# A change to a kernel

A Trainium2 kernel in raw Bass. Each change is traced through the code before it is run; then its result is given, and at the end why.

## The inputs

From the reference program:

~~~python
D_MODEL = 1024
BATCH = 1
SEQ = 256
DEPTH = 1
DEC_BATCH = 8
DEC_SEQ = 8
PAST_LEN = 2048
PAGE_SIZE = 128
D_MIX = D_MODEL
H_A = 4
DK_A = D_MIX // 2 // H_A
DV_A = D_MIX // 2 // H_A
H_B = 4
DV_B = D_MIX // 2 // H_B
DK_B = DV_B // 2
CONV_W = 4
CONV_CH = H_A * (2 * DK_A + DV_A)
CHUNK = 64
N_EXPERTS = 32
TOP_K = 4
D_FF = D_MODEL
SWIGLU_LIMIT = 7.0
SWIGLU_ALPHA = 1.702
MOE_BLOCK = 128
PLE_DIM = 256
EPS = 1e-6
NEG = -1e30
SPLITS = (CONV_CH, H_A * DV_A, H_A, H_A,
          H_B * DK_B, H_B * DK_B, H_B * DV_B, H_B * DV_B, H_B, H_B)
IN_W = sum(SPLITS)
kernel_name = "hymba_gdn_mlstm_moe_ple_step"
~~~

The reference program's inputs, by name, type and shape:

~~~text
x_prompt: float32 [1, 256, 1024]
x_sample: float32 [8, 8, 1024]
p_prompt: float32 [1, 1, 256, 256]
p_sample: float32 [1, 8, 8, 256]
state_conv: float32 [1, 8, 3, 1536]
state_gdn: float32 [1, 8, 4, 128, 128]
state_mlstm_c: float32 [1, 8, 4, 64, 128]
state_mlstm_n: float32 [1, 8, 4, 64]
state_mlstm_m: float32 [1, 8, 4]
norm_attn_g: float32 [1, 1024]
w_in: float32 [1, 1024, 3600]
conv_w: float32 [1, 4, 1536]
gdn_a_log: float32 [1, 4]
gdn_dt_bias: float32 [1, 4]
gdn_norm_g: float32 [1, 128]
mlstm_i_bias: float32 [1, 4]
mlstm_f_bias: float32 [1, 4]
mlstm_norm_g: float32 [1, 512]
w_out: float32 [1, 1024, 1024]
norm_moe_g: float32 [1, 1024]
router_w: float32 [1, 1024, 32]
router_b: float32 [1, 32]
expert_w_gu: float32 [1, 32, 1024, 2048]
expert_b_gu: float32 [1, 32, 2048]
expert_w_down: float32 [1, 32, 1024, 1024]
expert_b_down: float32 [1, 32, 1024]
norm_ple_g: float32 [1, 1024]
ple_gate_w: float32 [1, 1024, 1024]
ple_w: float32 [1, 256, 1024]
final_norm_g: float32 [1024]
~~~

## The kernel

This version passes the check below. Parts that the changes do not touch are left out, as marked.

~~~python
from contextlib import ExitStack
import concourse.bass as bass
from concourse import mybir
F32 = mybir.dt.float32
I32 = mybir.dt.int32
F32R = mybir.dt.float32r
ALU = mybir.AluOpType
ACT = mybir.ActivationFunctionType
AX = mybir.AxisListType.X
P = 128
D = 1024
KD = D // P
FF = 1024
H = 4
# ... lines 15 to 22 left out
ROWS = [128, 128, 64]
# ... lines 24 to 43 left out
def bc(ap, axis, n):
    v = ap.unsqueeze(axis)
    shape = list(v.shape)
    shape[axis] = n
    return v.to_broadcast(shape)
def build(nc, a, o):
    with ExitStack() as ctx:
# ... lines 51 to 53 left out
        def sem(name):
            if name not in sems:
                sems[name] = ctx.enter_context(nc.semaphore(name))
            return sems[name]
# ... lines 58 to 62 left out
        S = Sf[:, :].rearrange("p (s h v) -> p s h v", s=NSEQ, h=H)
# ... lines 64 to 66 left out
        ident = sb("ident", [P, P])
        ones = sb("ones", [P, P])
        upto = sb("upto", [P, P])
        upto_s = sb("upto_s", [64, 64])
        before = sb("before", [P, P])
# ... lines 72 to 93 left out
        igc = sb("igc", [P, 3, H])
        gcb = sb("gcb", [P, 3, 8])
# ... lines 96 to 122 left out
        MPREV, MCUM, MT, MNEW, DEN, RDEN, EINT, EMT, WL, FT = range(10)
        PB = [ctx.enter_context(nc.psum_tensor(f"bank{i}", [P, 512], F32)) for i in range(8)]
# ... lines 125 to 136 left out
        va = [take(H * (DK + 1)).rearrange("p (h v) -> p h v", h=H) for t in range(2)]
        assert at <= 4 * SLOTW
        at = 4 * SLOTW
        xcf = take(NCH * XC)
        xc = xcf.rearrange("p (c t) -> p c t", c=NCH)
        szo = take(8 * NTOK).rearrange("p (c t) -> p c t", c=8)
        lvl = take(7 * P).rearrange("p (l x) -> p l x", l=7)
        va.append(take(H * (DK + 1)).rearrange("p (h v) -> p h v", h=H))
        assert at <= NGU * SLOTW
        wbuf = [ring[:, (8 + 2 * i) * SLOTW:(10 + 2 * i) * SLOTW].rearrange("p (k n) -> p k n", k=KD) for i in range(2)]
        wo = ring[:, 8 * SLOTW:12 * SLOTW].rearrange("p (k n) -> p k n", k=KD)
        wple = ring[:, 8 * SLOTW:12 * SLOTW].rearrange("p (k n) -> p k n", k=KD)
        fgain = ring[:, 4 * SLOTW:4 * SLOTW + D]
        srow = ring[:, 10 * SLOTW:11 * SLOTW]
        xs = XS[:, :, :].rearrange("p t d -> p (t d)")
        vexp = [xs[0:64, 512 * i:512 * i + 512].rearrange("p (s v) -> p s v", s=4) for i in range(H)]
        crow = xcf[0:27, 0:NCH * P]
        scf = SC[:, :, :].rearrange("p b x -> p (b x)")
        vexp_m = [scf[0:64, 512 * i:512 * i + 512].rearrange("p (s v) -> p s v", s=4) for i in range(H)]
        def buf(i):
            return SC[:, i, :].rearrange("p (h x) -> p h x", h=H)
# ... lines 158 to 164 stand in the diff
        B_Y = [buf(6), xbuf[3], half(1, 0)]
        B_QK = [buf(7), buf(9), half(0, 1)]
        B_VB = [buf(8), buf(11), buf(13)]
        B_KBG = [None, buf(12), xbuf[4]]
        B_KD = [buf(10), buf(14), xbuf[5]]
        B_WT = [None, xbuf[0], None]
        strips = xcf[:, 0:3 * H * 280].rearrange("p (g c) -> p g c", c=280)
        def strip_rows(g):
            return strips[:, g:g + H, 24:280].rearrange("p h (s c) -> p h s c", c=32)[:, :, :, 0:LS]
        def strip(g, i):
            return strips[:, g, 24 + 32 * i - LS * (i % 4):56 + 32 * i - LS * (i % 4)]
# ... lines 176 to 185 stand in the diff
            return ap.rearrange("p h x -> p (h x)")
        B_TC = [paired(B_T[t])[:, 0:256].rearrange("p (h x) -> p h x", h=H) for t in range(2)]
        B_WC = [paired(B_T[t])[:, 256:512].rearrange("p (h x) -> p h x", h=H) for t in range(2)]
        B_YC = [paired(B_Y[t])[:, 0:256].rearrange("p (h x) -> p h x", h=H) for t in range(2)]
        HALF = [slice(0, 64), slice(64, 128)]
        identc = lvl[:, 6, 0:64]
        def proj_bank(j):
            return 4 + j % 4 if j < NCH else 6 + j % 2 if j < 19 else (2 if j % 2 else 6) if j < LATE else 0 if j == LATE else 2
        e_at = 0
        def etake(n):
            nonlocal e_at
            e_at += n
            assert e_at <= 15 * 512
            return scf[:, e_at - n:e_at]
        SEL = etake(3 * SL).rearrange("p (t s) -> p t s", t=3)
        SELG = etake(3 * P).rearrange("p (t h s) -> p t h s", t=3, h=2)
        SELT = etake(3 * P)
        xrow = etake(512)
        xg = etake(512).rearrange("p (j h s) -> p j h s", j=4, h=2)
        hS = etake(FF)
# ... lines 206 to 252 left out
        C_BANK = [4, 0, 3]
# ... lines 254 to 264 left out
        LAST_ORDER = (2, 0, 1)
        Y_ORDER = (0, 2, 1)
        Y_BANKS = [(5, 6), (3, 4), (2, 7)]
        ROUTED = {"larg": 1, "member": 2, "gates": 3, "half": 4, "tables": 5}
        TURNED = {"pT_ps": 1, "pos_ps": 2, "half_ps": 3, "half_xg": 4, "gT_ps": 5}
        TAKEN = {"pT": 1, "lexp": 2, "half": 3, "gT": 4}
        block = ctx.enter_context(nc.Block())
        @block.sync
        def _(sp):
# ... lines 274 to 277 left out
            for g, (_, c0) in enumerate(GROUPS):
# ... lines 279 to 287 left out
                if g == 0:
                    sp.dma_start(w16[:, :, 0:8], w_in[:, :, C_AB:C_AB + 8]).then_inc(sem("small_in"), 16)
                    sp.dma_start(w16[:, :, 8:16], w_in[:, :, C_IF:C_IF + 8]).then_inc(sem("small_in"), 16)
                    for i, name in enumerate(["gdn_a_log", "gdn_dt_bias", "mlstm_i_bias", "mlstm_f_bias"]):
                        sp.dma_start(bc16[:, 4 * i:4 * i + 4], a[name].to_broadcast([P, 4])).then_inc(sem("small_in"), 16)
                if g == 1:
# ... lines 294 to 296 left out
                    for s in range(NSEQ):
                        sp.dma_start(ms[LS * s:LS * s + LS, 2, MPREV, :], a["state_mlstm_m"][0, s:s + 1, :].to_broadcast([LS, H]))\
# ... lines 299 to 306 left out
                    sp.dma_start(rbias[:, :], a["router_b"].to_broadcast([P, NE])).then_inc(sem("moe_in"), 16)
# ... lines 308 to 322 left out
            sp.dma_start(o["m_p"][0], ms[0:1, 1, MNEW, :]).then_inc(sem("out"), 16)
# ... lines 324 to 344 left out
            sp.dma_start(o["m_s"][0], ms[0:LS * NSEQ:LS, 2, MNEW, :]).then_inc(sem("out"), 16)
# ... lines 346 to 374 left out
            sp.dma_start(fgain, a["final_norm_g"].rearrange("(o d) -> o d", o=1).to_broadcast([P, D])).then_inc(sem("fgain_in"), 16)
# ... lines 376 to 386 left out
        def _(pool):
            n = [0]
            def link(ins):
                n[0] += 1
                ins.then_inc(sem("pool_chain"), 1)
                pool.wait_ge(sem("pool_chain"), n[0])
# ... lines 393 to 397 left out
            fill(ident[:], 0.0)
            keep(ident[:], [[-1, P]], 0, 1, 1.0, ALU.not_equal)
            fill(nst[:], 1.0)
            nc.gpsimd.memset(ones[:], 1.0).then_inc(sem("consts"), 1)
# ... lines 402 to 410 left out
            fill(gcb[:], 0.0)
# ... lines 412 to 415 left out
            def rsqrt(ready, count, done, out, in_):
# ... lines 417 to 419 left out
                nc.gpsimd.tensor_tensor(out, in_, e.to_broadcast(sh), ALU.pow).then_inc(sem(done), 1)
# ... lines 421 to 459 left out
            link(nc.gpsimd.tensor_tensor(identc, ident[:, 0:64], ident[:, 64:128], ALU.add))
# ... lines 461 to 488 left out
        def _(pe):
            mm = nc.tensor.matmul
            turn = nc.tensor.transpose
            def bank(b, R, h, w):
                return PB[b][0:R, h * P:h * P + w]
            pe.wait_ge(sem("consts"), CONSTS["consts0"])
            def turn_state_rows():
                pe.wait_ge(sem("rows_in"), 16 * 2)
                for c in range(NCH):
                    turn(PB[1][:, 24 * c:24 * c + 24], srow[0:24, c * P:c * P + P], ident[0:24, 0:24])
            def turn_bias_rows():
                for c in range(16):
                    last = turn(PB[2][:, NE * c:NE * c + NE], srow[32:64, spread(c, 4)], ident[32:64, 32:64])
                last.then_inc(sem("rows_used"), 1)
            def turn_x(t):
                R = ROWS[t]
                pe.wait_ge(sem("xs"), t + 1)
                for hb in range(2):
# ... lines 507 to 509 left out
                    for k in range(4):
                        c = 4 * hb + k
                        last = turn(PB[4 + i % 2][:, k * P:k * P + R], XS[0:R, t, c * P:c * P + P], ident[0:R, 0:R])
                    last.then_inc(sem("xsT"), 1)
            def turn_rows_x(t, banks, added=None):
                R = ROWS[t]
                for hb in range(2):
                    if added is not None:
                        pe.wait_ge(sem("x1"), added + hb)
                    for k in range(4):
                        c = 4 * hb + k
                        last = turn(PB[banks[hb]][:, k * P:k * P + R], X[0:R, t, c * P:c * P + P], ident[0:R, 0:R])
# ... lines 522 to 524 left out
            turn(PB[0][:, 0:77], prow[:, :], ident[0:77, 0:77]).then_inc(sem("pcolT"), 1)
# ... lines 526 to 565 left out
            def norm_pair(p):
                if p == 0:
                    pe.wait_ge(sem("rows_out"), 2)
                for i in (2 * p, 2 * p + 1):
# ... lines 570 to 572 left out
                    mm(PB[1 + i % 2][:, 0:NTOK], ones[:], SC[:, 4 + i % 2, 0:NTOK], start=True, stop=True).then_inc(sem("nrm"), 1)
# ... lines 574 to 582 left out
            pe.wait_ge(sem("consts"), CONSTS["consts2"])
            for t in range(3):
                R = ROWS[t]
                mm(PB[0][0:R, 8 * t:8 * t + 8], upto[:] if t < 2 else upto_s[:], gl8[0:R, t, :], start=True, stop=True)
                mm(PB[0][0:R, 32 + 8 * t:40 + 8 * t], ones[:] if t < 2 else seg_s[:], gl8[0:R, t, :], start=True, stop=True)
            mm(PB[0][:, 64:128], ones[0:64, :], glx[:].rearrange("p s g -> p (s g)"), start=True, stop=True)\
                .then_inc(sem("cum"), 1)
            fill(2 * KD)
            norm_pair(0)
            fill(2 * KD)
            norm_pair(1)
            fill(2 * KD)
            norm_pair(2)
            fill(2 * KD)
            norm_pair(3)
            fill(2 * KD)
            pe.wait_ge(sem("cnew"), 1)
            pe.wait_ge(sem("proj_out"), NCH)
            for c in range(NCH):
                turn(bank(3 + c // 4, 27, c % 4, P), SC[:, 14, 27 * c:27 * c + 27], ident[:]).then_inc(sem("cnewT"), 1)
            fill(KD)
# ... lines 604 to 611 stand in the diff
                for h in range(H):
                    last = mm(bank(2, R, h, R), qkv[:, 4 + h, tk], qkv[:, h, tk], start=True, stop=True)
                last.then_inc(sem("kqv_ps"), 1)
                for h in range(H):
                    last = turn(bank(3, R, h, P), qkv[:, 4 + h, tk], ident[:])
                last.then_inc(sem("kqv_ps"), 1)
                for h in range(H):
                    last = turn(bank(4, R, h, P), qkv[:, 8 + h, tk], ident[:])
                last.then_inc(sem("kqv_ps"), 1)
            def turn_decay(t):
                R = ROWS[t]
                pe.wait_ge(sem("P1"), t + 1)
                for h in range(H):
                    last = turn(bank(5, R, h, R), B_P1[t][0:R, h, 0:R], ident[0:R, 0:R])
                last.then_inc(sem("A_ps"), 1)
            def halves(b, c0, lhs, rhs):
                for h in range(H):
                    for p in HALF:
                        last = mm(PB[b][p, c0 + 64 * h:c0 + 64 * h + 64], lhs(h, p), rhs(h, p), start=True, stop=True, skip_group_check=True)
                return last
            def invert_y(t, l, b):
# ... lines 633 to 635 left out
                                  start=True, stop=True, skip_group_check=True)
                elif l == 0:
                    last = halves(b, 0, lambda h, p: B_A[t][p, h, p], lambda h, p: ident[p, p])
                else:
                    last = halves(b, 0, lambda h, p: B_A[t][p, h, p], lambda h, p: B_WC[t][p, h, :])
                last.then_inc(sem("Y_ps"), 1)
            def invert_tw(t, l, b):
                if l == LH + 1:
                    for h in range(H):
                        last = mm(PB[b][0:64, 64 * h:64 * h + 64], B_TC[t][0:64, h, :], B_YC[t][0:64, h, :],
                                  start=True, stop=True, skip_group_check=True)
                elif l == 0:
                    last = halves(b, 0, lambda h, p: B_YC[t][p, h, :], lambda h, p: ident[p, p])
                else:
                    halves(b, 0, lambda h, p: B_YC[t][p, h, :], lambda h, p: B_TC[t][p, h, :])
                    last = halves(b, 256, lambda h, p: B_TC[t][p, h, :], lambda h, p: B_YC[t][p, h, :])
                last.then_inc(sem("TW_ps"), 1)
            def sample_step(n):
                tk = slice(256, 320)
                def out(j, h):
                    return PB[7][0:64, 256 * j + 64 * h:256 * j + 64 * h + 64]
# ... lines 657 to 664 stand in the diff
                    for h in range(H):
                        turn(out(0, h), B_P1[2][0:64, h, :], ident[0:64, 0:64])
                    for h in range(H):
                        last = mm(out(1, h), qkv[:, 4 + h, tk], qkv[:, h, tk], start=True, stop=True)
                elif n in (3, 4):
                    for h in range(H):
                        last = turn(bank(7, 64, h, P), qkv[:, (4 if n == 3 else 8) + h, tk], ident[:])
                else:
                    l, second = divmod(n - 5, 2)
                    for h in range(H):
                        Tl = ident[0:64, 0:64] if l == 0 else B_T[2][0:64, h, :]
                        if not second:
                            last = mm(out(0, h), B_A[2][0:64, h, :], ident[0:64, 0:64] if l == 0 else B_W[2][0:64, h, :],
                                      start=True, stop=True)
                        else:
                            if l < 2:
                                last = mm(out(0, h), B_Y[2][0:64, h, :], Tl, start=True, stop=True)
                            if l > 0:
                                last = mm(out(1, h), Tl, B_Y[2][0:64, h, :], start=True, stop=True)
                last.then_inc(sem("inv2_ps"), 1)
            pe.wait_ge(sem("cum_out"), 1)
# ... lines 686 to 733 left out
            def gdn_u(t):
# ... lines 735 to 740 left out
                if t > 0:
                    for h in range(H):
                        last = mm(bank(2, P, h, R), B_KBG[t][0:R, h, :], B_W[t][0:R, h, 0:R], start=True, stop=True)
                    last.then_inc(sem("wT_ps"), 1)
            def gdn_state_prompt():
                pe.wait_ge(sem("wT"), 1)
                pe.wait_ge(sem("Sp_done"), 1)
                for h in range(H):
                    mm(bank(1, P, h, P), B_WT[1][:, h, :], Sp[:, h, :], start=False, stop=True, skip_group_check=True)
                for h in range(H):
                    last = mm(bank(3, P, h, P), qkv[:, h, P:2 * P], Sp[:, h, :], start=True, stop=True)
# ... lines 752 to 765 left out
            def gdn_o(t):
                R = ROWS[t]
                pe.wait_ge(sem("vnew"), t + 1)
                for h in range(H):
                    last = mm(bank(2, R, h, P), B_QK[t][0:R, h, 0:R], B_VN[t][0:R, h, :], start=True, stop=True)
                last.then_inc(sem("o_ps"), 1)
                if t < 2:
                    if t == 1:
                        pe.wait_ge(sem("old_q"), 1)
                    for h in range(H):
                        last = mm(bank(3, P, h, P), B_KD[t][0:R, h, :], B_VN[t][0:R, h, :], start=True, stop=True)
                    last.then_inc(sem("dS_ps"), 1)
            def gdn_state_update(h):
                pe.wait_ge(sem("vx"), h + 1)
                if h == 1:
                    pe.wait_ge(sem("nums"), 3)
                if h > 1:
                    pe.wait_ge(sem("Ss_done"), h - 1)
                for n in range(2):
                    last = mm(PB[S_BANKS[h][n]][:, :], B_KD[2][32 * n:32 * n + 32, h, :], vexp[h][32 * n:32 * n + 32, :, :],
                              start=True, stop=True)
                last.then_inc(sem("dS_ps"), 1)
            def gdn_turn(t):
                R = ROWS[t]
                pe.wait_ge(sem("on"), t + 1)
                for h in range(H):
                    last = turn(bank(1 if t < 2 else 3, P, h, R), B_ON[t][0:R, h, :], ident[0:R, 0:R])
# ... lines 793 to 800 stand in the diff
                for q in range(2):
                    last = turn(bank(6, R, q, P), kp[:, q, tk], ident[:])
                last.then_inc(sem("kb_ps"), 1)
            def m_old_state_sample():
                pe.wait_ge(sem("C_in"), 32)
                pe.wait_ge(sem("strips"), 2)
                pe.wait_ge(sem("wT"), 2)
                for q in range(2):
                    for j in range(4):
                        for hh in range(2):
                            for g in range(2):
                                i = 4 * g + j
                                last = mm(PB[1][64 * hh + 32 * g:64 * hh + 32 * g + 32, 129 * q:129 * q + 129],
                                          strip(2 * H + 2 * q + hh, i), Cs[:, i, q, :], start=(j == 0), stop=(j == 3),
                                          skip_group_check=True)
                last.then_inc(sem("qC_ps"), 1)
            def m_last_max(t):
                pe.wait_ge(sem("mt"), t + 1)
                mm(PB[7][0:ROWS[t], 0:H], lastr[:] if t < 2 else lastr_s[:], ms[0:ROWS[t], t, MT, :], start=True, stop=True)\
                    .then_inc(sem("mnew_ps"), 1)
            def m_turn_scores(t):
                R = ROWS[t]
                pe.wait_ge(sem("s"), t + 1)
                for h in range(H):
                    last = turn(bank(5, R, h, R), M_S[0:R, h, 0:R], ident[0:R, 0:R])
                last.then_inc(sem("sT_ps"), 1)
            def m_num(t):
# ... lines 828 to 830 left out
                for h in range(H):
                    last = mm(PB[4 + 3 * (h // 2)][0:R, 129 * (h % 2):129 * (h % 2) + 129], M_ST[0:R, h, 0:R], va[t][0:R, h, :],
                              start=True, stop=True)
                last.then_inc(sem("num_ps"), 1)
            def m_old_state(t):
                pe.wait_ge(sem("kw"), t + 1)
# ... lines 837 to 841 left out
            def m_update(t):
                pe.wait_ge(sem("nums"), t + 1)
                for q in range(2):
                    for hh in range(2):
                        last = mm(PB[4][:, 129 * q:129 * q + 129], M_KW[:, 2 * q + hh, :], va[t][:, 2 * q + hh, :],
                                  start=(hh == 0), stop=(hh == 1))
                last.then_inc(sem("dC_ps"), 1)
            def m_forget_sample():
                pe.wait_ge(sem("fx"), 1)
                mm(PB[6][:, 0:NSEQ * H], ones[0:64, :], fx[:].rearrange("p s h -> p (s h)"), start=True, stop=True)\
                    .then_inc(sem("ft_ps"), 1)
            def m_update_sample(q, hh):
                pe.wait_ge(sem("vx"), H + q + 1)
                pe.wait_ge(sem("Ss_done"), 3 + q)
                for n in range(2):
                    last = mm(PB[CS_BANKS[q][n]][:, :], M_KW[32 * n:32 * n + 32, 2 * q + hh, :], vexp_m[2 * q + hh][32 * n:32 * n + 32, :, :],
# ... lines 858 to 860 left out
            def m_sums_sample():
                for i in range(4):
                    last = mm(PB[3][:, NTOK + NSEQ * (i // 2):NTOK + NSEQ * (i // 2) + NSEQ], M_KW[0:64, i, :], inds[:, :],
                              start=(i % 2 == 0), stop=(i % 2 == 1), skip_group_check=True)
                last.then_inc(sem("dC_ps"), 1)
            def m_turn(t):
                R = ROWS[t]
                pe.wait_ge(sem("hn"), t + 1)
                for h in range(H):
                    last = turn(bank(7, P, h, R), M_ON[t][0:R, h, :], ident[0:R, 0:R])
# ... lines 871 to 932 left out
            for t in range(3):
                R = ROWS[t]
                for k in range(2):
                    last = turn(PB[PT_BANKS[k]][:, OFF[t]:OFF[t] + R], ptk[0:R, t, P * k:P * k + P], ident[0:R, 0:R])
# ... lines 937 to 977 left out
            mm(PB[6][:, POS + NE:POS + 4 * NE], ones[:, :], bc(mem[:, 0, :], 1, 3), start=True, stop=False, skip_group_check=True)
            mm(PB[6][:, POS:POS + NE], before[:, :], mem[:, 0, :], start=False, stop=True, skip_group_check=True)
            mm(PB[6][:, POS + NE:POS + 2 * NE], before[:, :], mem[:, 1, :], start=False, stop=True, skip_group_check=True)
            mm(PB[6][:, POS + 2 * NE:POS + 4 * NE], ones[:, :], bc(mem[:, 1, :], 1, 2), start=False, stop=False, skip_group_check=True)
            mm(PB[6][:, POS + 2 * NE:POS + 3 * NE], before[0:64, :], mem[0:64, 2, :], start=False, stop=True, skip_group_check=True)
            mm(PB[6][:, POS + 3 * NE:POS + 4 * NE], ones[0:64, :], mem[0:64, 2, :], start=False, stop=True, skip_group_check=True)\
# ... lines 984 to 995 left out
            def turn_rows(b):
                pe.wait_ge(sem("xrow"), b + 1)
                for j in range(4):
                    last = turn(PB[7][:, P * j:P * j + P], xrow[:, spread(j, 2)], ident[:, :])
                last.then_inc(sem("xg_ps"), 1)
            def turn_select(b, bank):
                pe.wait_ge(sem("selg"), b + 1)
                for t in range(3):
                    last = turn(PB[bank][:, P * t:P * t + P], SELG[:, t, :, :].rearrange("p h s -> p (h s)"), ident[:, :])
# ... lines 1005 to 1011 left out
            def turn_half(i):
                if i:
                    pe.wait_ge(sem("xrow"), 1)
                else:
                    pe.wait_ge(sem("taken"), TAKEN["half"])
                for j in (2 * i, 2 * i + 1):
                    last = turn(PB[2 if i else 7][:, P * j:P * j + P], xrow[:, spread(j, 2)], ident[:, :])
# ... lines 1019 to 1073 left out
            def turn_hidden(b):
# ... lines 1075 to 1077 left out
                for m in range(KD):
                    last = turn(PB[2 + m // 4][:, P * (m % 4):P * (m % 4) + P], hS[:, spread(m, 4)], ident[:, :])
# ... lines 1080 to 1084 left out
            def turn_gates():
                pe.wait_ge(sem("gate4"), 1)
                turn(PB[2][0:2 * NSEQ, NTOK:NTOK + P], nrow[:, :, :].rearrange("p s q -> p (s q)"), ident[:])
                for t in range(3):
                    last = turn(PB[2][:, OFF[t]:OFF[t] + ROWS[t]], gate4[0:ROWS[t], t, :, :].rearrange("p g e -> p (g e)"), ident[0:ROWS[t], 0:ROWS[t]])
# ... lines 1090 to 1114 left out
            pe.wait_ge(sem("routed"), ROUTED["half"])
# ... lines 1116 to 1208 left out
        def _(act):
            A = nc.scalar.activation
            n = [0]
            def link(ins):
                n[0] += 1
                ins.then_inc(sem("act_chain"), 1)
                act.wait_ge(sem("act_chain"), n[0])
# ... lines 1216 to 1225 left out
            link(A(XS[:, 0, 0:1], ones[:, 0:1], ACT.Square))
# ... lines 1227 to 1242 left out
            A(z8[:].rearrange("p t g -> p (t g)"), z8[:].rearrange("p t g -> p (t g)"), ACT.Ln, bias=ones[:, 0:1])\
# ... lines 1244 to 1293 left out
            def decay(t):
                R = ROWS[t]
                act.wait_ge(sem("edarg"), t + 1)
                A(B_ED[t][0:R, :, 0:R], B_ED[t][0:R, :, 0:R], ACT.Exp).then_inc(sem("ed"), 1)
            for j in range(LATE):
                if j == 18:
                    act.wait_ge(sem("rows_stored"), 32)
                if 18 <= j <= 21:
                    ins = A(strips[:, 3 * (j - 18):3 * (j - 17), :].rearrange("p g c -> p (g c)"), ones[:, 0:1].to_broadcast([P, 3 * 280]),
# ... lines 1303 to 1331 left out
            def ps(b, R, w):
                return PB[b][0:R, :].rearrange("p (h x) -> p h x", h=H)[:, :, 0:w]
            def take_weights(t):
                act.wait_ge(sem("wT_ps"), t)
                if t == 1:
                    A(B_WT[1][:, :, :], ps(2, P, P), ACT.Copy, scale=-1.0).then_inc(sem("wT"), 1)
                else:
                    A(strip_rows(H), ps(2, P, 64).rearrange("p h (s i) -> p h s i", i=LS), ACT.Copy, scale=-1.0).then_inc(sem("wT"), 1)
            def take_values(t):
# ... lines 1341 to 1345 left out
                src = ps(1, R, P) if t < 2 else PB[3][64:128, :].rearrange("p (h x) -> p h x", h=H)
                A(B_VN[t][0:R, :, :], src, ACT.Copy).then_inc(sem("vnew"), 1)
            def take_scores(t):
                R = ROWS[t]
                act.wait_ge(sem("sT_ps"), t + 1)
                A(M_ST[0:R, :, 0:R], ps(5, R, R), ACT.Copy).then_inc(sem("sT"), 1)
            def decay_scores(t):
# ... lines 1353 to 1355 left out
                A(M_P[0:R, :, 0:R], M_P[0:R, :, 0:R], ACT.Exp).then_inc(sem("pexp"), 1)
# ... lines 1357 to 1363 left out
            A(Sp, ps(3, P, P), ACT.Copy).then_inc(sem("Sp_done"), 1)
# ... lines 1365 to 1421 left out
            def take_select(b, bank):
                act.wait_ge(sem("selT_ps"), b + 1)
                A(SELT, PB[bank][:, 0:3 * P], ACT.Copy).then_inc(sem("selT"), 1)
# ... lines 1425 to 1491 left out
        def _(dve):
            V = nc.vector
            n = [0]
            def link(ins):
                n[0] += 1
                ins.then_inc(sem("dve_chain"), 1)
                dve.wait_ge(sem("dve_chain"), n[0])
            def tell(ins, name, by=1):
                ins.then_inc(sem(name), by)
# ... lines 1501 to 1522 left out
            tell(V.tensor_reduce(stack[:, :], ident[:, :].rearrange("p (g e) -> p e g", g=4), AX, ALU.add), "g16_part")
# ... lines 1524 to 1537 left out
            V.tensor_tensor(igc[:, :, :], g16[:, :, 8:12], bc(bc16[:, 8:12], 1, 3), ALU.add)
# ... lines 1539 to 1558 left out
            for i in range(12):
                if i == 2:
                    dve.wait_ge(sem("cum"), 1)
                    for dst, c in ((gcb, 0), (gto, 32)):
# ... lines 1563 to 1565 left out
                    V.tensor_copy(ex[:, :, 0:4], gcb[:, :, 0:4])
                    V.tensor_tensor(ex[:, :, 4:8], gto[:, :, 0:4], gcb[:, :, 0:4], ALU.subtract)
                    V.tensor_tensor(igc[:, :, :], igc[:, :, :], gcb[:, :, 4:8], ALU.subtract)
                    tell(V.tensor_copy(ex[:, :, 8:12], gto[:, :, 0:4]), "exarg")
                if i in (7, 9, 11):
                    unit_length((i - 7) // 2)
                ch = (4 + i) if i < 4 else (i - 4 if i < 8 else i)
                dve.wait_ge(sem("proj_out"), i + 1)
                if i >= 2:
                    dve.wait_ge(sem("silu"), i - 1)
                acc = scf[:, 512 * (i % 2):512 * (i % 2) + L]
                for w in range(CW):
                    tap = pcol[:, 24 + 12 * w + ch:25 + 12 * w + ch]
                    if w == 0:
                        ins = V.tensor_scalar(acc, xc[:, ch, 0:L], tap, None, ALU.mult)
                    else:
                        ins = V.scalar_tensor_tensor(acc, xc[:, ch, w:w + L], tap, acc, ALU.mult, ALU.add)
                    if w < CW - 1:
                        link(ins)
                tell(ins, "conv")
            new = SC[:, 14, 0:27 * NCH].rearrange("p (c r) -> p c r", c=NCH)
            V.tensor_copy(new[:, :, 0:3], xc[:, :, TP:TP + 3])
            tell(V.tensor_copy(new[:, :, 3:27].rearrange("p c (s w) -> p c s w", w=3),
                               xc[:, :, XCW:XC].rearrange("p c (s x) -> p c s x", s=NSEQ)[:, :, :, LS:XCS]), "cnew")
            unit_length(3)
            dve.wait_ge(sem("expx"), 2)
# ... lines 1592 to 1606 stand in the diff
                link(V.tensor_tensor(B_ED[t][0:R, :, 0:R], Rps, bc(gcb[0:R, t, 0:4], 2, R), ALU.subtract))
                tell(V.tensor_tensor(B_ED[t][0:R, :, 0:R], B_ED[t][0:R, :, 0:R], bc(nU, 1, H), ALU.add), "edarg")
                dve.wait_ge(sem("kqv_ps"), 4 * t + 3)
                if t > 0:
                    V.tensor_tensor(B_KBG[t][0:R, :, :], ps(3, P), bc(kco[0:R, t, :], 2, P), ALU.mult)
                V.tensor_tensor(B_KD[t][0:R, :, :], ps(3, P), bc(ex[0:R, t, 4:8], 2, P), ALU.mult)
                dve.wait_ge(sem("kqv_ps"), 4 * t + 4)
                V.tensor_tensor(B_VB[t][0:R, :, :], ps(4, P), bc(beta[0:R, t, :], 2, P), ALU.mult)
                dve.wait_ge(sem("ed"), t + 1)
                dve.wait_ge(sem("kqv_ps"), 4 * t + 1)
# ... lines 1617 to 1625 stand in the diff
                return PB[b][p, 256 * j:256 * j + 256].rearrange("p (h x) -> p h x", h=H)
            def invert_y(t, l, n, b):
                dve.wait_ge(sem("Y_ps"), n)
                if l == LH + 1:
                    tell(V.tensor_copy(B_YC[t][0:64, :, :], half_bank(b, 0, HALF[0])), "Y")
                else:
                    tell(V.tensor_tensor(B_YC[t], half_bank(b, 0), bc(lvl[:, l, 0:64], 1, H), ALU.mult), "Y")
            def invert_tw(t, l, n, b):
                if l == 0:
                    dve.wait_ge(sem("Y"), n)
                    V.tensor_tensor(B_WC[t], bc(identc, 1, H), B_YC[t], ALU.subtract)
                dve.wait_ge(sem("TW_ps"), n)
                if l == LH + 1:
                    tell(V.tensor_scalar(B_W[t][0:64, :, 64:128], half_bank(b, 0, HALF[0]), -1.0, None, ALU.mult), "TW")
                    return
                ins = V.tensor_tensor(B_TC[t], bc(identc, 1, H) if l == 0 else B_TC[t], half_bank(b, 0), ALU.subtract)
                if l == LH:
                    for p in HALF:
                        ins = V.tensor_tensor(B_W[t][p, :, p], B_WC[t][p, :, :], half_bank(b, 1, p), ALU.subtract)
                elif l > 0:
                    ins = V.tensor_tensor(B_WC[t], B_WC[t], half_bank(b, 1), ALU.subtract)
                tell(ins, "TW")
            def sample_step(step):
# ... lines 1649 to 1651 left out
                if step == 1:
                    link(V.tensor_tensor(B_ED[2][0:64, :, :], z[0], bc(gcb[0:64, 2, 0:4], 2, 64), ALU.subtract))
                    tell(V.tensor_tensor(B_ED[2][0:64, :, :], B_ED[2][0:64, :, :], bc(negU_s[:], 1, H), ALU.add), "edarg")
                    dve.wait_ge(sem("ed"), 3)
                    link(V.tensor_tensor(B_P1[2][0:64, :, :], z[1], B_ED[2][0:64, :, :], ALU.mult))
                    ins = V.tensor_tensor(B_P1[2][0:64, :, :], B_P1[2][0:64, :, :], bc(before[0:64, 0:64], 1, H), ALU.mult)
                elif step == 2:
                    V.tensor_tensor(B_QK[2][0:64, :, :], z[1], B_ED[2][0:64, :, :], ALU.mult)
                    ins = V.tensor_tensor(B_A[2][0:64, :, :], z[0], bc(beta[0:64, 2, :], 2, 64), ALU.mult)
                elif step == 3:
                    V.tensor_tensor(B_KBG[2][0:64, :, :], wide, bc(kco[0:64, 2, :], 2, P), ALU.mult)
                    ins = V.tensor_tensor(B_KD[2][0:64, :, :], wide, bc(ex[0:64, 2, 4:8], 2, P), ALU.mult)
                elif step == 4:
                    ins = V.tensor_tensor(B_VB[2][0:64, :, :], wide, bc(beta[0:64, 2, :], 2, P), ALU.mult)
                else:
                    l, second = divmod(step - 5, 2)
                    if not second:
                        ins = V.tensor_tensor(B_Y[2][0:64, :, :], z[0], bc(lvl[0:64, l, 0:64], 1, H), ALU.mult)
                    else:
                        old = [bc(ident[0:64, 0:64], 1, H)] * 2 if l == 0 else [B_T[2][0:64, :, :], B_W[2][0:64, :, :]]
                        if l < 2:
                            V.tensor_tensor(B_T[2][0:64, :, :], old[0], z[0], ALU.subtract)
                        ins = V.tensor_tensor(B_W[2][0:64, :, :], old[1], B_Y[2][0:64, :, :] if l == 0 else z[1], ALU.subtract)
# ... lines 1675 to 1681 stand in the diff
                if l < 5:
                    sample_step(2 * l + 1)
                for t in range(2):
                    invert_tw(t, l, 2 * l + t + 1, 3 * t + 1)
                if l < 5:
                    sample_step(2 * l + 2)
            def ps(b, R, w):
                return PB[b][0:R, :].rearrange("p (h x) -> p h x", h=H)[:, :, 0:w]
            def mv(t, i):
                return ms[0:ROWS[t], t, i, :]
            def moments(t, i, src):
                R = ROWS[t]
                link(V.tensor_tensor(SQ[0:R, :, :], src, src, ALU.mult))
                link(V.tensor_reduce(st[0:R, t, i, :], SQ[0:R, :, :], AX, ALU.add))
                tell(V.tensor_scalar(st[0:R, t, i, :], st[0:R, t, i, :], 1.0 / DK, EPS, ALU.mult, ALU.add), "hms")
            def normed(t, i, src, out, name):
                R = ROWS[t]
                dve.wait_ge(sem("hrs"), 2 * t + i + 1)
                tell(V.tensor_tensor(out[0:R, :, :], src[0:R, :, :], bc(ms[0:R, t, 10 + i, :], 2, DK), ALU.mult), name)
            def mix(t, i, b):
                R = ROWS[t]
# ... lines 1703 to 1707 left out
                tell(V.tensor_tensor(xT[:, 4 * i:4 * i + 4, tk], ps(b, P, R), szo[:, 4 * i:4 * i + 4, tk], ALU.mult), "mix")
            def gdn_old(t):
                R = ROWS[t]
                dve.wait_ge(sem("wqS_ps"), t)
                link(V.tensor_tensor(B_O[t][0:R, :, :], ps(3, R, P), bc(ex[0:R, t, 0:4], 2, P), ALU.mult))
                V.nop().then_inc(sem("old_q"), 1)
            def gdn_out(t):
                R = ROWS[t]
                dve.wait_ge(sem("o_ps"), t + 1)
                if t == 0:
                    link(V.tensor_copy(B_O[t][0:R, :, :], ps(2, R, P)))
                else:
                    link(V.tensor_tensor(B_O[t][0:R, :, :], B_O[t][0:R, :, :], ps(2, R, P), ALU.add))
            def gdn_state(t):
                dve.wait_ge(sem("Sp_done"), 1)
                link(V.tensor_tensor(Sp, Sp, bc(ex[:, 1, 8:12], 2, DK), ALU.mult))
                dve.wait_ge(sem("dS_ps"), 2)
                tell(V.tensor_tensor(Sp, Sp, ps(3, P, P), ALU.add), "Sp_done")
            def gdn_spread(h):
                tell(V.tensor_tensor(vexp[h][:, :, :], bc(B_VN[2][0:64, h, :], 1, 4), bc(inds4[:, :], 2, DK), ALU.mult), "vx")
            def gdn_add(h):
                dve.wait_ge(sem("decayed"), h + 1)
# ... lines 1730 to 1740 stand in the diff
                R = ROWS[t]
                nL = negL[:] if t < 2 else negL_s[:]
                dve.wait_ge(sem("C_ps"), t + 1)
                Cps = PB[C_BANK[t]][0:R, 0:4 * R].rearrange("p (h x) -> p h x", h=H)
                link(V.tensor_tensor(M_P[0:R, :, 0:R], Cps, bc(nL, 1, H), ALU.add))
                link(V.tensor_reduce(mv(t, MCUM), M_P[0:R, :, 0:R], AX, ALU.max))
                link(V.tensor_tensor(mv(t, MCUM), mv(t, MCUM), mv(t, MPREV), ALU.max))
                tell(V.tensor_tensor(mv(t, MT), gcb[0:R, t, 4:8], mv(t, MCUM), ALU.add), "mt")
                V.tensor_tensor(M_P[0:R, :, 0:R], M_P[0:R, :, 0:R], bc(mv(t, MCUM), 2, R), ALU.subtract)
                link(V.tensor_tensor(mv(t, EINT), mv(t, MPREV), mv(t, MCUM), ALU.subtract))
                dve.wait_ge(sem("mt"), t + 1)
                tell(V.tensor_scalar(mv(t, EMT), mv(t, MT), -1.0, None, ALU.mult), "marg")
            def m_scores(t):
                R = ROWS[t]
                dve.wait_ge(sem("pexp"), t + 1)
                dve.wait_ge(sem("qkb_ps"), t + 1)
                tell(V.tensor_tensor(M_S[0:R, :, 0:R], ps(5, R, R), M_P[0:R, :, 0:R], ALU.mult), "s")
            def m_weights(t):
                R = ROWS[t]
                dve.wait_ge(sem("mnew_ps"), t + 1)
                tell(V.tensor_copy(mv(t, MNEW), PB[7][0:R, 0:H]), "mnew")
                dve.wait_ge(sem("mnew"), t + 1)
                V.tensor_tensor(mv(t, WL), igc[0:R, t, :], mv(t, MNEW), ALU.subtract)
                link(V.tensor_tensor(mv(t, FT), mv(t, MPREV), mv(t, MNEW), ALU.subtract))
                tell(V.tensor_tensor(ms[0:R, t, WL:FT + 1, :], ms[0:R, t, WL:FT + 1, :], bc(gto[0:R, t, 4:8], 1, 2), ALU.add), "warg")
            def m_keys(t):
                R = ROWS[t]
                if t == 0:
                    link(V.memset(M_KW[:, :, :], 0.0))
                dve.wait_ge(sem("wexp"), t + 1)
                dve.wait_ge(sem("kb_ps"), t + 1)
                for hh in range(2):
                    ins = V.tensor_tensor(M_KW[0:R, hh::2, 64 * hh:64 * hh + 64],
                                          PB[6][0:R, 0:256].rearrange("p (q x) -> p q x", q=2)[:, :, 64 * hh:64 * hh + 64],
                                          bc(ms[0:R, t, WL, hh::2], 2, DQ), ALU.mult)
                tell(ins, "kw")
            def m_out(t):
# ... lines 1778 to 1800 left out
                link(V.scalar_tensor_tensor(mv(t, DEN), M_NUM[0:R, :, DK], -1.0, M_NUM[0:R, :, DK], ALU.mult, ALU.max))
                link(V.tensor_tensor(mv(t, DEN), mv(t, DEN), mv(t, EMT), ALU.max))
                link(V.reciprocal(mv(t, RDEN), mv(t, DEN)))
                link(V.tensor_tensor(M_N[0:R, :, :], M_NUM[0:R, :, 0:DK], bc(mv(t, RDEN), 2, DK), ALU.mult))
                moments(t, 1, M_N[0:R, :, :])
            def m_state(t):
                src = PB[4][:, 0:258].rearrange("p (q v) -> p q v", q=2)
                V.tensor_copy(ftp[0:64, 0, :], ms[0:64, 1, FT, 0::2])
                link(V.tensor_copy(ftp[64:128, 0, :], ms[64:128, 1, FT, 1::2]))
                dve.wait_ge(sem("Cp_done"), 1)
                link(V.tensor_tensor(Cp, Cp, bc(ftp[:, 0, :], 2, DK + 1), ALU.mult))
                dve.wait_ge(sem("dC_ps"), 2)
                tell(V.tensor_tensor(Cp, Cp, src, ALU.add), "Cp_done")
            def m_spread(q):
                for hh in range(2):
                    ins = V.tensor_tensor(vexp_m[2 * q + hh][:, :, :], bc(va[2][0:64, 2 * q + hh, 0:DK], 1, 4), bc(inds4[:, :], 2, DK), ALU.mult)
                tell(ins, "vx")
            def m_add(q):
                dve.wait_ge(sem("decayed"), H + q + 1)
                dve.wait_ge(sem("dC_ps"), 3 + q)
                for n in range(2):
                    ins = V.tensor_tensor(Cs[:, 4 * n:4 * n + 4, q, 0:DK], Cs[:, 4 * n:4 * n + 4, q, 0:DK],
                                          PB[CS_BANKS[q][n]][:, :].rearrange("p (s v) -> p s v", s=4), ALU.add)
                tell(ins, "Cs_done")
            def m_add_sums():
                dve.wait_ge(sem("decayed"), H + 2)
# ... lines 1827 to 1833 stand in the diff
            moments(0, 0, B_O[0][:, :, :])
# ... lines 1835 to 1841 stand in the diff
            normed(0, 1, M_N, M_ON[0], "hn")
            m_max(1)
            mix(0, 1, 7)
            gdn_old(1)
            m_scores(1)
            gdn_out(1)
            moments(1, 0, B_O[1][:, :, :])
            m_weights(1)
# ... lines 1850 to 1856 stand in the diff
            m_state(1)
            normed(1, 1, M_N, M_ON[1], "hn")
            m_max(2)
            mix(1, 1, 7)
            m_scores(2)
            m_weights(2)
            m_keys(2)
            tell(V.tensor_tensor(fx[:, :, :], bc(ms[0:64, 2, FT, :], 1, NSEQ), bc(lasts[:, :], 2, H), ALU.mult), "fx")
            gdn_old(2)
            gdn_out(2)
            moments(2, 0, B_O[2][0:64, :, :])
            gdn_spread(0)
            add_attention(0, 1)
            normed(2, 0, B_O[2], B_ON[2], "on")
            m_out(2)
            dve.wait_ge(sem("ft_ps"), 1)
            for hh in range(2):
                ins = V.tensor_copy(ftp[64 * hh:64 * hh + 64, :, :],
                                    PB[6][64 * hh:64 * hh + 64, 0:NSEQ * H].rearrange("p (s h) -> p s h", h=H)[:, :, hh::2])
            tell(ins, "fx")
            mix(2, 0, 3)
# ... lines 1878 to 1896 left out
            for m2 in range(2):
                dst = X[0:64, 2, 512 * m2:512 * m2 + 512]
                tell(V.tensor_tensor(dst, dst, PB[7][64 * m2:64 * m2 + 64, :], ALU.add), "x1")
# ... lines 1900 to 1921 left out
            for t in range(3):
                ins = V.tensor_tensor_scan(INC[:, t, :], ones[:, 0:NE], EQ[:, t, :], 0.0, ALU.mult, ALU.add)
# ... lines 1924 to 1976 left out
            def hidden(b, out):
                e = b if type(b) is int else dve.value_load(etab[0:1, bass.ds(b, 1)], min_val=0, max_val=NE - 1)
                def biased(dst, h, c0):
                    for i in range(2):
                        ins = V.tensor_tensor(dst[:, 4 * i:4 * i + 4, :],
                                              PB[2 + i][:, :].rearrange("p (k h s) -> p k h s", k=4, h=2)[:, :, h, :],
                                              bgu[:, c0 + 4 * i:c0 + 4 * i + 4, bass.ds(e, 1)].to_broadcast([P, 4, SL]), ALU.add)
# ... lines 1984 to 2027 left out
            link(V.tensor_tensor_scan(cum, ones[:, 0:NE], nov, 0.0, ALU.mult, ALU.add))
# ... lines 2029 to 2086 left out
            for i in range(6):
                t, m2 = LAST_ORDER[i // 2], i % 2
                R = ROWS[t]
                dve.wait_ge(sem("gate"), i + 1)
                dve.wait_ge(sem("pw"), 2 * t + m2 + 1)
                link(V.tensor_tensor(gsc[i % 2][0:R, :], gsc[i % 2][0:R, :], pw[t][0:R, 512 * m2:512 * m2 + 512], ALU.mult))
                dst = X[0:R, t, 512 * m2:512 * m2 + 512]
# ... lines 2094 to 2103 left out
            for m2 in range(2):
                cols = slice(512 * m2, 512 * m2 + 512)
# ... lines 2106 to 2130 left out
~~~

## The check

Each version is built for the chip and then run in the instruction-level simulator with its race detector on. The run must end, and the outputs must be finite and agree with the reference within bounds. A version can fail by a data race, a semaphore race, a deadlock, NaN or inf, wrong values, a read of memory that it has not written, or a refusal by the build. The simulator fills memory that was never written with NaN and refuses most reads of bytes that still belong to an earlier tile.

## Change 1, to the kernel above

~~~diff
--- before.py
+++ after.py
@@ -158,7 +158,7 @@
         xbuf = [xs[:, 512 * i:512 * i + 512].rearrange("p (h x) -> p h x", h=H) for i in range(6)]
         def half(i, j):
             return SC[:, i, 256 * j:256 * j + 256].rearrange("p (h x) -> p h x", h=H)
-        B_DG, B_ED, B_P1, SQ = [buf(0), buf(15), half(2, 0)], [buf(1), buf(1), half(1, 0)], [buf(2), buf(2), half(2, 1)], buf(1)
+        B_ED, B_P1, SQ = [buf(1), buf(15), half(1, 0)], [buf(2), buf(2), half(2, 1)], buf(1)
         B_A = [buf(3), xbuf[0], half(2, 0)]
         B_T = [buf(4), xbuf[1], half(2, 1)]
         B_W = [buf(5), xbuf[2], half(0, 0)]
@@ -176,10 +176,9 @@
         B_VN = [xbuf[3], xbuf[3], buf(2)]
         B_O = [xbuf[1], xbuf[1], buf(11)]
         B_ON = [buf(2), buf(2), buf(9)]
-        M_DG, M_P, M_S, M_ST, M_KW = buf(15), buf(4), buf(6), buf(3), buf(5)
+        M_P, M_S, M_ST, M_KW = buf(4), buf(6), buf(3), buf(5)
         M_NUM = scf[:, 7 * 512:7 * 512 + H * 129].rearrange("p (h v) -> p h v", h=H)
         M_N, M_ON = buf(10), [xbuf[2], xbuf[2], buf(6)]
-        DIAG = {"gdn0": 1, "gdn1": 2, "gdn2": 3, "m0": 4, "m1": 5, "m2": 6}
         NLV = [7, 7, 3]
         LH = 5
         def paired(ap):
@@ -604,8 +603,13 @@
             def prepare(t):
                 R, o0 = ROWS[t], OFF[t]
                 tk = slice(o0, o0 + R)
-                pe.wait_ge(sem("diag"), DIAG[f"gdn{t}"])
-                mm(PB[0][0:R, 0:4 * R], ones[0:R, 0:R], B_DG[t][0:R, :, 0:R], start=True, stop=True).then_inc(sem("R_ps"), 1)
+                if t > 0:
+                    pe.wait_ge(sem("edarg"), t)
+                for h in range(H):
+                    last = turn(bank(0, R, h, R), gcb[0:R, t, h:h + 1].to_broadcast([R, R]), ident[0:R, 0:R])
+                last.then_inc(sem("R_ps"), 1)
+                if t > 0:
+                    pe.wait_ge(sem("scored"), t)
                 for h in range(H):
                     last = mm(bank(1, R, h, R), qkv[:, 4 + h, tk], qkv[:, 4 + h, tk], start=True, stop=True)
                 last.then_inc(sem("kqv_ps"), 1)
@@ -657,8 +661,8 @@
                 if n > 1:
                     pe.wait_ge(sem("inv2"), n - 1)
                 if n == 1:
-                    pe.wait_ge(sem("diag"), DIAG["gdn2"])
-                    mm(PB[7][0:64, 0:256], ones[0:64, 0:64], B_DG[2][0:64, :, :], start=True, stop=True)
+                    for h in range(H):
+                        turn(out(0, h), gcb[0:64, 2, h:h + 1].to_broadcast([64, 64]), ident[0:64, 0:64])
                     for h in range(H):
                         last = mm(out(1, h), qkv[:, 4 + h, tk], qkv[:, 4 + h, tk], start=True, stop=True)
                 elif n == 2:
@@ -793,8 +797,11 @@
                 last.then_inc(sem("mixT_ps"), 1)
             def m_scores(t):
                 R, tk = ROWS[t], slice(OFF[t], OFF[t] + ROWS[t])
-                pe.wait_ge(sem("diag"), DIAG[f"m{t}"])
-                mm(PB[C_BANK[t]][0:R, 0:4 * R], ones[0:R, 0:R], M_DG[0:R, :, 0:R], start=True, stop=True).then_inc(sem("C_ps"), 1)
+                for h in range(H):
+                    last = turn(PB[C_BANK[t]][0:R, R * h:R * h + R], igc[0:R, t, h:h + 1].to_broadcast([R, R]), ident[0:R, 0:R])
+                last.then_inc(sem("C_ps"), 1)
+                if t > 0:
+                    pe.wait_ge(sem("kw"), t)
                 for h in range(H):
                     last = mm(bank(5, R, h, R), qm[:, h, tk], kp[:, h // 2, tk], start=True, stop=True)
                 last.then_inc(sem("qkb_ps"), 1)
@@ -1592,15 +1599,11 @@
             link(V.tensor_tensor(kco[:, :, :], beta[:, :, :], ex[:, :, 0:4], ALU.mult))
             V.nop().then_inc(sem("cum_out"), 1)
             dve.wait_ge(sem("qkn"), 8)
-            def decay_diag(t):
-                tell(V.tensor_tensor(B_DG[t][:, :, :], bc(ident[:, :], 1, H), bc(gcb[:, t, 0:4], 2, P), ALU.mult), "diag")
             def prepare(t):
                 R = ROWS[t]
                 nU = negU[:] if t < 2 else negU_s[:]
                 def ps(b, w):
                     return PB[b][0:R, :].rearrange("p (h x) -> p h x", h=H)[:, :, 0:w]
-                if t == 0:
-                    decay_diag(0)
                 V.memset(B_W[t][64:128, :, 0:64], 0.0)
                 dve.wait_ge(sem("R_ps"), t + 1)
                 Rps = PB[0][0:R, 0:4 * R].rearrange("p (h x) -> p h x", h=H)
@@ -1617,9 +1620,7 @@
                 link(V.tensor_tensor(B_P1[t][0:R, :, 0:R], ps(1, R), B_ED[t][0:R, :, 0:R], ALU.mult))
                 tell(V.tensor_tensor(B_P1[t][0:R, :, 0:R], B_P1[t][0:R, :, 0:R], bc(before[0:R, 0:R], 1, H), ALU.mult), "P1")
                 dve.wait_ge(sem("kqv_ps"), 4 * t + 2)
-                V.tensor_tensor(B_QK[t][0:R, :, 0:R], ps(2, R), B_ED[t][0:R, :, 0:R], ALU.mult)
-                if t == 0:
-                    decay_diag(1)
+                tell(V.tensor_tensor(B_QK[t][0:R, :, 0:R], ps(2, R), B_ED[t][0:R, :, 0:R], ALU.mult), "scored")
                 dve.wait_ge(sem("A_ps"), t + 1)
                 tell(V.tensor_tensor(B_A[t][0:R, :, 0:R], ps(5, R), bc(beta[0:R, t, :], 2, R), ALU.mult), "A")
             def half_bank(b, j, p=slice(0, P)):
@@ -1675,7 +1676,6 @@
                 tell(ins, "inv2")
             prepare(0)
             prepare(1)
-            tell(V.tensor_tensor(B_DG[2][0:64, :, :], bc(ident[0:64, 0:64], 1, H), bc(gcb[0:64, 2, 0:4], 2, 64), ALU.mult), "diag")
             for l in range(7):
                 for t in range(2):
                     invert_y(t, l, 2 * l + t + 1, 3 * t)
@@ -1730,11 +1730,9 @@
                 dve.wait_ge(sem("dS_ps"), 2 + h + 1)
                 V.tensor_tensor(S[:, 0:4, h, :], S[:, 0:4, h, :], ps(S_BANKS[h][0], P, P), ALU.add)
                 tell(V.tensor_tensor(S[:, 4:8, h, :], S[:, 4:8, h, :], ps(S_BANKS[h][1], P, P), ALU.add), "Ss_done")
-            def m_diag(t):
-                R = ROWS[t]
-                tell(V.tensor_tensor(M_DG[0:R, :, 0:R], bc(ident[0:R, 0:R], 1, H), bc(igc[0:R, t, :], 2, R), ALU.mult), "diag")
+            def m_previous(t):
                 if t == 1:
-                    V.tensor_copy(mv(1, MPREV), mv(0, MNEW))
+                    link(V.tensor_copy(mv(1, MPREV), mv(0, MNEW)))
                 if t == 2:
                     dve.wait_ge(sem("S_in"), 16 + 16 * NSEQ)
             def m_max(t):
@@ -1827,7 +1825,6 @@
                 dve.wait_ge(sem("dC_ps"), 5)
                 tell(V.tensor_tensor(nrow[:, :, :], Cs[:, :, :, DK],
                                      PB[3][:, NTOK:NTOK + 2 * NSEQ].rearrange("p (q s) -> p s q", q=2), ALU.add), "Cs_done")
-            m_diag(0)
             m_max(0)
             gdn_out(0)
             m_scores(0)
@@ -1835,7 +1832,7 @@
             m_weights(0)
             m_keys(0)
             normed(0, 0, B_O[0], B_ON[0], "on")
-            m_diag(1)
+            m_previous(1)
             mix(0, 0, 1)
             m_out(0)
             dve.wait_ge(sem("wT_ps"), 1)
@@ -1850,7 +1847,7 @@
             gdn_state(1)
             m_keys(1)
             normed(1, 0, B_O[1], B_ON[1], "on")
-            m_diag(2)
+            m_previous(2)
             mix(1, 0, 1)
             m_out(1)
             add_attention(0, 0)
~~~

### Trace

1. Hunks in order.
- Names: `B_DG` goes, and `B_ED[1]` moves from `buf(1)` to `buf(15)`. `B_P1` and `SQ` keep their places.
- Names: `M_DG` (`buf(15)`) and the table `DIAG` go.
- PE `prepare`: the `diag` wait and ones-matmul into bank 0 become four transposes of a broadcast `gcb` column. New waits are `edarg` and `scored`, for t > 0.
- PE `sample_step` n == 1: the same replacement in bank 7, columns 0:256, with no wait left.
- PE `m_scores`: the same from `igc` into bank `C_BANK[t]` = 4, 0, 3. `kw >= t` comes before the bank 5 matmuls.
- DVE `prepare`: `decay_diag` goes; the `B_QK` product now increments `scored`.
- DVE: the third diagonal product goes, and `m_diag` becomes `m_previous` with a linked copy. The t = 0 call is dropped.

2. Values. The old matmul gave out[i, h, j] = sum over k of 1 * ident[k, j] * g[k, h] = g[j, h]. The new `turn` has in[k, i] = g[k, h] for every i, so out[i, j] = in[j, i] = g[j, h]. The result is the same.
Layout at R = 128: `bank(0, R, h, R)` starts at 128h, and the reader takes `PB[0][0:R, 0:4 * R]`. Layout at R = 64, n == 1: `out(0, h)` starts at 64h with four blocks of 64. `m_scores` writes at `R * h`, read back as `0:4 * R` split by head. `prepare` runs only for t = 0 and 1, so its stride of 128 matches R. The shapes agree.

3. Is the operand legal? `gcb[0:R, t, h:h + 1]` is [R, 1], broadcast to step 0 along the free dimension. Partitions still come from dim 0 with a one-row step, as the Trainium skill's SBUF page requires. All is F32 and the output is fp32 in PSUM. At most 128 columns per transpose keeps each inside a bank.
An fp32 transpose may clear `has_written` bits over the bank. Neighbouring results in banks 0, 4 and 7 are all `start=True, stop=True` single matmuls, and nothing accumulates across them; in bank 3 at t = 2 an accumulating group stands beside the transposes, but in partitions 64:128, while they write 0:64. Data already written is not cleared. Closed.

4. Who writes `gcb` and `igc`? Pool fills `gcb` with zero, DVE copies it after `cum`, and `igc` is finished by the subtract at i == 2. Later on DVE, `link(V.tensor_tensor(kco...` waits for a later instruction of the same FIFO queue, and then `V.nop().then_inc(sem("cum_out"), 1)` fires. The nop alone would prove nothing, but the linked wait in front of it does. PE has `pe.wait_ge(sem("cum_out"), 1)` before the step sequence. Rows 0:64 suffice for t = 2. Closed.

5. Buffer move. `B_ED[1] = buf(15)` is written by DVE, exponentiated by ACT `decay(1)` after `edarg >= 2`, and read by DVE after `ed >= 2`. The bytes were formerly `B_DG[1]`, written in `prepare(0)`, so the new first write comes later than the old one. `M_DG`, another named user of them, is gone. The `etake` area stops at 15 * 512, below slot 15. `B_ED[2] = half(1, 0)` overlaps only slot 1, whose `B_ED[0]` readers precede it on DVE, with the linked waits of `prepare(1)` in between. Closed.

6. PE `prepare(1)`, bank 0. DVE reads `Rps` in a linked subtract, then the add increments `edarg` to 1. PE waits for `edarg >= 1` before rewriting bank 0. No sample increment can meet it first, since `sample_step(1)` follows both prepares on DVE. Closed.

7. PE `prepare(1)`, banks 1 to 4. DVE order in `prepare(0)`: bank 3 (`B_KD`), bank 4 (`B_VB`), bank 1 (`B_P1`), bank 2 (`B_QK`, `scored`). `scored >= 1` therefore covers all four, since the increment rides on the last reader. DVE raises it before waiting for `A_ps`, and it needs only `R_ps`, `kqv_ps` 1 to 4 and `ed`, so PE waiting there forms no cycle whether `turn_decay(0)` comes before or after. Bank 5 waits for `P1 >= 2`, issued after the bank 5 read of `A`. Closed.

8. What did the removed first wait also carry? DVE ran `dve.wait_ge(sem("qkn"), 8)` between `cum_out` and `decay_diag(0)`, so `diag >= 1` implied that q and k were normalised. Now t = 0 has no wait inside `prepare`, and `qkv[:, 4 + h, tk]` is read at once. Does PE wait for `qkn` elsewhere? Line 685 waits for `cum_out`; lines 686 to 733 are left out, and so is the body of `unit_length`. If DVE itself writes the normalised channels, `unit_length(3)` precedes the `kco` link and `cum_out` covers it. If another engine writes them, PE needs an explicit wait. The old `cum_out` wait was already redundant with `diag >= 1` if `prepare(0)` followed directly, which shows that PE's waits were not reduced to `diag` alone. The point stays open without a demonstrated fault.

9. PE `sample_step(1)`, bank 7. The old wait `diag >= 3` meant DVE had finished `prepare(1)`. DVE consumes this step after `invert_y` of l = 0 for t = 0 and 1. On PE the l = 0 `invert_y` reads `B_A[1]`, whose producer signals `A` as the last act of `prepare(1)`, directly before the old diagonal. With the same order on PE, that gives the same point. Bank 7's earlier user is the projection, taken by ACT before. The PE call order and the `A` wait are among left-out lines; no printed line contradicts it.

10. PE `m_scores`, bank 5. For t = 1, `kw >= 1` follows DVE `m_scores(0)`, the reader of bank 5, through `m_weights(0)` and `m_keys(0)`. The transposed scores are read by ACT and announced by `sT`. The old `diag` carried no `sT` either, so that order rests on the same left-out wait as before. For t = 2, `kw >= 2` likewise follows DVE `m_scores(1)`; bank 5 is written again by `m_old_state(1)`, and its reader `m_out(1)` is ordered by the `nums` wait in `m_update(1)`. `kw` depends on `mnew_ps` and `kb_ps` of the earlier t, so no cycle is visible.

11. PE `m_scores`, C banks, written before the `kw` wait. At t = 0, bank 4 was last read by DVE `invert_tw(1, 6, ...)`, which raises `TW`; PE has to follow that `TW` before `m_scores(0)`, by a wait in left-out lines. At t = 1, bank 0 was last the bank of projection j = `LATE`, taken by ACT, which raises `proj_out`. At t = 2, bank 3 holds `dS_ps`, read by `gdn_state(1)`. Would the transpose overtake it? `gdn_turn(1)` waits for `on >= 2`, raised by `normed(1, 0, ...)` after `gdn_state(1)`, which orders bank 3 if `m_scores(2)` follows it. DVE runs `mix(1, 0, 1)`, fed by that turn, before `m_max(2)`, which fits that order. The main PE call list is left out, so this is supported and not proved.

12. DVE `m_previous(1)`: the linked copy of `MNEW` precedes `m_max(1)`, and `m_weights(0)` wrote `MNEW`. `m_previous(2)` keeps the `S_in` wait. The t = 0 call did only the diagonal. No printed line still uses `diag`, `B_DG` or `M_DG`. Closed.

13. Weighing. Values, shapes, operands, buffers and printed counts all close. The riskiest new accesses are the early PE reads of `qkv` (step 8) and the unwaited write of bank 3 (step 11). The second is closed by `pe.wait_ge(sem("on"), t + 1)` under the likely order; the first rests on `cum_out` or a left-out wait. If either were missing, the failure would be a data race. The replacement waits `edarg`, `scored` and `kw` cover each printed bank reuse, so the forecast is a pass.

Verdict before the run: it passes the check (chance of passing: 66 in 100).

### Result

The version passed the check. It also gave the right result on a Trainium2 chip.

## Why change 1 passed

A near version failed with a data race:

~~~text
PsumBankConflict: PSUM bank conflict (core 0): PE WRITE(bank2) and the earlier DVE READ(bank2) both use PSUM bank 2, partitions 0-31, and nothing orders them: the earlier instruction is DVE instruction #110 and engine PE is only synchronized with DVE instructions through #109.
Prior Instruction I-3733 : DVE TensorTensor wait:S[kqv_ps]>=2 out=[dt.float32@SC_set+3584:[[8192, 128], [1, 512]]] in=[dt.float32@bank2_set:[[512, 128], [1, 512]], dt.float32@SC_set+512:[[8192, 128], [1, 512]]] op=AluOpType.mult 
[cut]
~~~

From that version to this one:

~~~diff
--- before.py
+++ after.py
@@ -159,5 +159,5 @@
         def half(i, j):
             return SC[:, i, 256 * j:256 * j + 256].rearrange("p (h x) -> p h x", h=H)
-        B_ED, B_P1, SQ = [buf(1), buf(1), half(1, 0)], [buf(2), buf(2), half(2, 1)], buf(1)
+        B_ED, B_P1, SQ = [buf(1), buf(15), half(1, 0)], [buf(2), buf(2), half(2, 1)], buf(1)
         B_A = [buf(3), xbuf[0], half(2, 0)]
         B_T = [buf(4), xbuf[1], half(2, 1)]
@@ -609,4 +609,6 @@
                     last = turn(bank(0, R, h, R), gcb[0:R, t, h:h + 1].to_broadcast([R, R]), ident[0:R, 0:R])
                 last.then_inc(sem("R_ps"), 1)
+                if t > 0:
+                    pe.wait_ge(sem("scored"), t)
                 for h in range(H):
                     last = mm(bank(1, R, h, R), qkv[:, 4 + h, tk], qkv[:, 4 + h, tk], start=True, stop=True)
@@ -1619,5 +1621,5 @@
                 tell(V.tensor_tensor(B_P1[t][0:R, :, 0:R], B_P1[t][0:R, :, 0:R], bc(before[0:R, 0:R], 1, H), ALU.mult), "P1")
                 dve.wait_ge(sem("kqv_ps"), 4 * t + 2)
-                V.tensor_tensor(B_QK[t][0:R, :, 0:R], ps(2, R), B_ED[t][0:R, :, 0:R], ALU.mult)
+                tell(V.tensor_tensor(B_QK[t][0:R, :, 0:R], ps(2, R), B_ED[t][0:R, :, 0:R], ALU.mult), "scored")
                 dve.wait_ge(sem("A_ps"), t + 1)
                 tell(V.tensor_tensor(B_A[t][0:R, :, 0:R], ps(5, R), bc(beta[0:R, t, :], 2, R), ALU.mult), "A")
~~~

The easiest place to break is the reuse of bank 2 between `prepare(0)` and `prepare(1)`. Before the change, PE waited for `DIAG["gdn1"]`, which is 2. DVE's `decay_diag(1)` raised `diag` to 2 only after the `B_QK` product, so that wait also protected the bank 2 read.

With the diagonals gone, `scored` takes over. DVE raises it on the `B_QK` product itself, the last of its reads of banks 3, 4, 1 and 2, and PE runs `pe.wait_ge(sem("scored"), t)` before rewriting banks 1 to 4.

The near version lacked both lines. Its message names a DVE TensorTensor waiting `kqv_ps` >= 2, writing SC+3584 (7 * 512, so `buf(7)`, `B_QK[0]`) from bank2 and SC+512 (`buf(1)`, `B_ED[0]`). PE was synchronized only through DVE #109, likely the `P1` product just before. The PE write is likely the `kqv_ps` matmul of `prepare(1)`; its instruction line is cut.

The deciding rule is in the message and the Trainium skill's PSUM page: two engines on one bank and partition group need an order between them. `edarg` orders bank 0 alone, since it is raised earlier. The transposes give the same values as the ones-matmul, g[j, h].

The trace in hindsight. Step 7 decided it: the increment rides on the last reader of banks 1 to 4, and the near version's conflict confirms that this wait is needed.

Step 13 is false in "`edarg`, `scored` and `kw` cover each printed bank reuse". The `C_ps` transposes into banks 4, 0 and 3 stand before the `kw` wait, with no wait in front of them in `m_scores`; step 11 itself relied on `on` and `TW`.

Steps 8, 9 and 11 rested partly on left-out PE lines; the inference in step 8 about PE's other waits was a guess. The pass settles for the checker that `qkv`, bank 7 and the C banks are ordered; which left-out wait does it is not shown.

To carry over. When a producer step and its semaphore wait are removed, list every earlier read on that engine's queue that the wait also covered, bank by bank, and check that a replacement or remaining increment sits on the last of those reads, on a later compute instruction, or behind a wait that covers them.
